# A change to a kernel

A Trainium2 kernel in Tile. Each change is traced through the code before it is run; then its result is given, and at the end why.

## The inputs

From the reference program:

~~~python
D_MODEL = 1024
BATCH = 1
SEQ = 2048
DEPTH = 1
D_MIX = D_MODEL
RWKV_WIDTH = D_MIX // 2
RWKV_HEAD_DIM = 64
RWKV_HEADS = RWKV_WIDTH // RWKV_HEAD_DIM
DECAY_LORA = 64
ICLR_LORA = 64
GATE_LORA = 128
GLA_V_WIDTH = D_MIX - RWKV_WIDTH
GLA_HEADS = 4
GLA_DV = GLA_V_WIDTH // GLA_HEADS
GLA_DK = GLA_DV // 2
GLA_K_WIDTH = GLA_HEADS * GLA_DK
GLA_GATE_LORA = 16
GLA_TAU = 16.0
GLA_CHUNK = 16
N_GROUPS = 4
EXPERTS_PER_GROUP = 8
N_EXPERTS = N_GROUPS * EXPERTS_PER_GROUP
TOP_K = 2
D_EXPERT = 512
MOE_BLOCK = 128
RMS_EPS = 1e-6
RWKV_GN_EPS = 64e-5
RWKV_SPLITS = (RWKV_WIDTH, RWKV_WIDTH, RWKV_WIDTH, DECAY_LORA, DECAY_LORA, ICLR_LORA, ICLR_LORA, GATE_LORA)
GLA_SPLITS = (GLA_K_WIDTH, GLA_K_WIDTH, GLA_V_WIDTH, GLA_GATE_LORA, GLA_GATE_LORA, GLA_V_WIDTH)
RWKV_COLS = sum(RWKV_SPLITS)
D_IN_PROJ = RWKV_COLS + sum(GLA_SPLITS)
kernel_name = 'bidir_hybrid_rwkv7_gla_hmoe'
~~~

The reference program's inputs, by name, type and shape:

~~~text
x: float32 [1, 2048, 1024]
ln1_w: float32 [1, 1024]
w_in: float32 [1, 1024, 3488]
rw_mu: float32 [1, 1920]
rw_w0_f: float32 [1, 512]
rw_w2_f: float32 [1, 64, 512]
rw_w0_b: float32 [1, 512]
rw_w2_b: float32 [1, 64, 512]
rw_a0_f: float32 [1, 512]
rw_a2_f: float32 [1, 64, 512]
rw_a0_b: float32 [1, 512]
rw_a2_b: float32 [1, 64, 512]
rw_g2: float32 [1, 128, 512]
rw_k_k: float32 [1, 512]
rw_k_a: float32 [1, 512]
rw_r_k: float32 [1, 8, 64]
rw_ln_w: float32 [1, 512]
rw_ln_b: float32 [1, 512]
gla_gw2_f: float32 [1, 16, 256]
gla_gb_f: float32 [1, 256]
gla_gw2_b: float32 [1, 16, 256]
gla_gb_b: float32 [1, 256]
gla_norm_w: float32 [1, 512]
w_out: float32 [1, 1024, 1024]
ln2_w: float32 [1, 1024]
moe_w_coarse: float32 [1, 1024, 4]
moe_b_coarse: float32 [1, 4]
moe_w_fine: float32 [1, 1024, 32]
moe_b_fine: float32 [1, 32]
moe_w_gate: float32 [1, 32, 1024, 512]
moe_w_up: float32 [1, 32, 1024, 512]
moe_w_down: float32 [1, 32, 512, 1024]
ln_f_w: float32 [1024]
~~~

## The kernel

This version passes the check below. Parts that the changes do not touch are left out, as marked.

~~~python
import math
from contextlib import ExitStack, nullcontext
import concourse.bass as bass
import concourse.tile as tile
from concourse import mybir
from concourse._compat import with_exitstack
from concourse.masks import make_identity
F32 = mybir.dt.float32
F16 = mybir.dt.float16
F32R = mybir.dt.float32r
I32 = mybir.dt.int32
AF = mybir.ActivationFunctionType
ALU = mybir.AluOpType
AX = mybir.AxisListType
PSUM = bass.MemoryType.PSUM
DRAM = bass.MemoryType.DRAM
T = 2048
D = 1024
NT = T // 128
CH = 64
NCH = T // CH
NP = 4
# ... lines 23 to 29 left out
NV = sum(n for _, n in VECS)
# ... lines 31 to 36 left out
def tile_kernel(ctx, tc, I, out, dbg=None, stop=99):
    nc = tc.nc
    V, S, G, P = nc.vector, nc.scalar, nc.gpsimd, nc.tensor
    dram = ctx.enter_context(tc.tile_pool(name="dram", bufs=1, space=DRAM))
    const = ctx.enter_context(tc.tile_pool(name="const", bufs=1))
# ... lines 42 to 44 left out
    sBG = dram.tile([NT, 128, 2, NP, 128], F32, name="sBG")
    sVT = dram.tile([NT, 128, 512], F32, name="sVT")
    sY = dram.tile([NT, 128, NP, 128], F32, name="sY")
    sW = dram.tile([NP, 2, 2, 64, 1024], F32, name="sW")
    sQ = dram.tile([NP, 2, 2, 64, 1024], F32, name="sQ")
    sLT = dram.tile([8, 128, 4, 256], F16, name="sLT")
    sGQ = dram.tile([NT, 128, 4, 256], F32, name="sGQ")
    sGV = dram.tile([NT, 128, 512], F32, name="sGV")
    sGL = dram.tile([64, T], F32, name="sGL")
    sGM = dram.tile([128, 4, NT, 2], F32, name="sGM")
    sOG = dram.tile([NT, 128, 4, 128], F32, name="sOG")
    sGO = dram.tile([NT, 128, 512], F32, name="sGO")
    sX2 = dram.tile([NT, 128, D], F32, name="sX2")
    sH = dram.tile([T, 2 * D], F16, name="sH")
    sT = dram.tile([2048 + 128, 32], I32, name="sT")
    sYb = dram.tile([2 * T, D], F32, name="sYb")
    idf = const.tile([128, 128], F32, name="idf")
    make_identity(nc, idf)
    bones = const.tile([128, 128], F32, name="bones")
    V.memset(bones, 0.0)
# ... lines 65 to 70 stand in the diff
    kks = const.tile([128, NP], F32, name="kks")
    hm = const.tile([128, 15], F32, name="hm")
    hw0 = const.tile([128, 2, NP], F32, name="hw0")
    ha0 = const.tile([128, 2, NP], F32, name="ha0")
    hka = const.tile([128, NP], F32, name="hka")
    oka = const.tile([128, NP], F32, name="oka")
    nwg = const.tile([128, 4], F32, name="nwg")
    VC = lambda nme, i=0: vec[:, VOFF[nme] + i:VOFF[nme] + i + 1]
    VS = lambda nme, n: vec[:, VOFF[nme]:VOFF[nme] + n]
    def rsqrt(pool, ss, scale, eps):
        v = pool.tile([128, 1], F32, name="rsv")
        y = pool.tile([128, 1], F32, name="rsy")
        u = pool.tile([128, 1], F32, name="rsu")
        V.tensor_scalar(v, ss, scale, eps, op0=ALU.mult, op1=ALU.add)
        S.activation(y, v, AF.Sqrt)
        V.reciprocal(y, y)
        V.scalar_tensor_tensor(u, y, v, y, op0=ALU.mult, op1=ALU.mult)
        V.tensor_scalar(u, u, -0.5, 1.5, op0=ALU.mult, op1=ALU.add)
        V.tensor_tensor(y, y, u, op=ALU.mult)
        return y
    pool = lambda name, bufs=1, **kw: tc.tile_pool(name=name, bufs=bufs, reuse_waits="tile", **kw)
# ... lines 92 to 95 left out
    xh = big.tile([128, 8, T], F16, name="xh")
    xl = big.tile([128, 8, T], F16, name="xl")
    def split(wh, wl, src):
        S.activation(wh, src, AF.Copy, scale=SW)
        V.scalar_tensor_tensor(wl, src, SW, wh, op0=ALU.mult, op1=ALU.subtract)
    def weights(c0, wh, wl, n=128):
        for q in range(2):
            wr = wp.tile([128, 512], F32, name="wr", bufs=3).rearrange("p (k c) -> p k c", c=128)
            nc.sync.dma_start(wr[:, :, :n], I["w_in"][0, q * 512:(q + 1) * 512, c0:c0 + n].rearrange("(k p) c -> p k c", p=128))
            split(wh[:, 4 * q:4 * q + 4, 0:n], wl[:, 4 * q:4 * q + 4, 0:n], wr[:, :, :n])
    wsh = wp.tile([128, 4, 8, 128], F16, name="wsh", bufs=1)
    wsl = wp.tile([128, 4, 8, 128], F16, name="wsl", bufs=1)
    place = iter(range(1 << 20))
    def halves(c0):
        i = next(place) % 4
        weights(c0, wsh[:, i], wsl[:, i])
        return wsh[:, i], wsl[:, i]
    def block(wt, j):
        ps = pp.tile([128, 512], F32, name="ip")
        o = slice(j * 512, (j + 1) * 512)
        for i, (w, xx) in enumerate(((wt[0], xh), (wt[0], xl), (wt[1], xh))):
# ... lines 117 to 121 left out
    def pull(gen, n=1):
        for _ in range(n):
# ... lines 124 to 130 left out
    def stream(cts, fin):
        wts = [halves(ct * 128) for ct in cts]
        old = None
        for j in range(5):
            pf, qt = [], []
            for i in range(3):
                if j < 4:
                    p = lo.tile([128, 514], F32, name=f"pf{i}", bufs=2)
                    q = pch.tile([128, 512], F32, name=f"ch{i}")
                    ps = yield from block(wts[i], j)
                    S.activation(p[:, 1:513], ps, AF.Copy, scale=IS2)
                    S.activation(q, ps, AF.Identity, scale=oms[:, cts[i]:cts[i] + 1])
                    if j == 0:
                        G.memset(p[:, 0:1], 0.0)
                    else:
                        G.tensor_copy(p[:, 0:1], old[0][i][:, 512:513])
                    pf.append(p)
                    qt.append(q)
                if j > 0:
                    po, qo = old[0][i], old[1][i]
                    if j < 4:
                        G.tensor_copy(po[:, 513:514], pf[i][:, 1:2])
                    else:
                        G.memset(po[:, 513:514], 0.0)
# ... lines 155 to 189 left out
        S.activation(z, z, AF.Tanh, scale=0.5)
        V.tensor_scalar(z, z, 0.5, 0.5, op0=ALU.mult, op1=ALU.add)
        for pi in range(NP):
            ps = pm.tile([128, 512], F32, name="ms")
# ... lines 194 to 208 left out
        nc.scalar.dma_start(l1b, bass.AP(tensor=I["ln1_w"].tensor, offset=I["ln1_w"].offset, ap=[[0, 128], [1, D]]))
# ... lines 210 to 242 left out
                pv = pm.tile([128, 512], F32, name="ms")
# ... lines 244 to 256 left out
        for _ in L0:
# ... lines 258 to 264 left out
        pz = pm.tile([128, 512], F32, name="ms")
# ... lines 266 to 272 left out
        V.tensor_scalar(L, L, 0.5, 0.5, op0=ALU.mult, op1=ALU.add)
        V.tensor_tensor_scan(L, rmask, L, 0.0, op0=ALU.mult, op1=ALU.add)
# ... lines 275 to 324 left out
        pt = pm.tile([128, 4, 128], F32, name="ms")
# ... lines 326 to 330 left out
    def inverse(d, pi, go):
# ... lines 332 to 364 left out
        src = (go, qq[0])
        yield
        yield
        for i in range(2):
            yield
            ps = pm.tile([128, 16, 32], F32, name="ms")
# ... lines 371 to 376 left out
            src = (z, qq[1])
# ... lines 378 to 389 left out
            ps = pm.tile([128, 512], F32, name="ms")
# ... lines 391 to 397 left out
            ps = pm.tile([128, 512], F32, name="ms")
# ... lines 399 to 433 left out
        for pi in range(NP):
# ... lines 435 to 459 left out
        G.tensor_tensor(kf, kf, kb, op=ALU.add)
        V.scalar_tensor_tensor(kf, kf, VC("rw_r_k", pi), r[:, o], op0=ALU.mult, op1=ALU.mult)
        pb = pm.tile([128, 512], F32, name="ms")
# ... lines 463 to 467 left out
    for u, (pi, bi, d) in enumerate(units):
        if bi == 0 and d == 0:
            gos.append([sa.tile([128, 16, 32], F32, name=f"go{z}") for z in range(2)])
# ... lines 471 to 502 left out
    def decays(j, pd):
# ... lines 504 to 512 left out
            pz = pd.tile([128, 512], F32, name="ms")
# ... lines 514 to 517 left out
        S.activation(A_, A_, AF.Exp, scale=-1.0)
        yield
        S.activation(A_, A_, AF.Ln, bias=1.0)
        yield
        for i, (tl, d) in enumerate(un):
# ... lines 523 to 526 left out
            if d == 0:
                V.tensor_copy(gmx[:, i, :, 1], a3[:, :, 127])
                src = a3
            else:
                V.tensor_scalar(gmx[:, i, :, 1], a3[:, :, 127], -1.0, None, op0=ALU.mult)
                G.tensor_tensor(b, b, a, op=ALU.subtract)
                src = b3
            V.tensor_copy(gmx[:, i, :, 0], src[:, :, 63])
            V.tensor_tensor(b3, src, gmx[:, i, :, 0:1].to_broadcast([128, 4, 128]), op=ALU.subtract)
# ... lines 536 to 538 left out
        for i in range(4):
            S.activation(A_[:, i], B_[:, i], AF.Exp, scale=1.0 / 16)
            S.activation(B_[:, i], B_[:, i], AF.Exp, scale=-1.0 / 16)
            yield
    nxt = decays(0, pm)
    for _ in A:
        pull(nxt)
    for _ in nxt:
# ... lines 547 to 551 left out
    wcol = const.tile([128, NT, 2], F32, name="wcol")
    ovl = const.tile([1, 3, 64], I32, name="ovl")
    bcast = lambda a, n: bass.AP(tensor=a.tensor, offset=a.offset, ap=[[0, 128], [1, n]])
# ... lines 555 to 561 left out
    ps2 = pp2.enter_context(pool("ps2", 2, space=PSUM))
# ... lines 563 to 570 left out
    cur = {}
    def vload(s):
        res = []
        for d in range(2):
# ... lines 575 to 578 left out
            res.append(z)
        return res
    cur["uv"] = vload(0)
    for d in range(2):
        G.memset(cur["uv"][d][BR[d]], 0.0)
    def chain(s):
        last, second = s == NCH - 1, s >= NCH // 2
        ar, bt, uv = [], [], cur["uv"]
        tb = cl.tile([128, 8, 128], F32, name="tb")
        for d in range(2):
# ... lines 589 to 593 left out
            ar.append(z)
            eng.dma_start(tb[BR[d]], sG[d][c, BR[d]])
            if not last:
                z = cl.tile([128, 8, 64], F32, name=f"bt{d}")
                eng.dma_start(z, sBT[d][c].rearrange("p q (h k) -> p (q h) k", h=2))
                bt.append(z)
        if not last:
            cur["uv"] = vload(s + 1)
        if s % 2 == 0:
            cur["y"] = cq.tile([128, 2, NP, 128], F32, name="yt")
            if second:
                cur["l"] = cy.tile([128, 2, NP, 128], F32, name="yl")
                for d in range(2):
                    nc.scalar.dma_start(cur["l"][:, d], sY[chunk(d, s) // 2])
        yt = cur["y"]
        col = lambda d: slice(64 * (chunk(d, s) % 2), 64 * (chunk(d, s) % 2) + 64)
        bank = lambda n="xu": [ps2.tile([128, 4, 64], F32, name=n) for _ in range(2)]
        HD = [(hf, d) for hf in range(2) for d in range(2)]
        px = bank()
        for i in range(4):
            for hf, d in HD:
# ... lines 615 to 621 stand in the diff
        def yhalf(st):
            for q in range(NP):
                for d in range(2):
                    for hh in range(2):
                        h, o = 2 * q + hh, py[d][64 * hh:64 * hh + 64, q, :]
                        if st == 0:
                            with tc.issue_after(first[d, hh]) if (d, hh) in first else nullcontext():
                                m = P.matmul(o, uv[d][:, h, :], ar[d][:, h, 64:128], start=(d, hh) not in first, stop=False,
                                             skip_group_check=True)
                            first.setdefault((d, hh), m.ins)
# ... lines 632 to 634 left out
        if not last:
            for d in range(2):
                G.tensor_tensor(cur["uv"][d][BR[d]], uv[d][BR[d]], fd[BR[d], :, fcol(d, s)].unsqueeze(2).to_broadcast([64, 8, 64]), op=ALU.mult)
        yield
        pu = bank()
        for i in range(4):
            for hf, d in HD:
                h = 4 * hf + i
                P.matmul(pu[hf][BR[d], i, :], tb[BR[d], h, 0:64], xs[BR[d], h, :], start=True, stop=True)
        for hf in range(2):
            S.activation(uv[0][BR[0], 4 * hf:4 * hf + 4, :], pu[hf][BR[0]], AF.Copy)
            V.tensor_copy(uv[1][BR[1], 4 * hf:4 * hf + 4, :], pu[hf][BR[1]])
        yield
        if not last:
# ... lines 649 to 653 left out
            for hf, d in HD:
                o = cur["uv"][d][BR[d], 4 * hf:4 * hf + 4, :]
# ... lines 656 to 658 left out
        for d in range(2):
            o = yt[:, d, :, col(d)]
            if second:
                V.tensor_tensor(o, py[d], cur["l"][:, d, :, col(d)], op=ALU.add)
            else:
                S.activation(o, py[d], AF.Copy)
# ... lines 665 to 668 left out
    def post(s, yt):
# ... lines 670 to 675 left out
            pm = ps2.tile([128, 512], F32, name="ms")
# ... lines 677 to 680 left out
            pv = ps2.tile([128, 512], F32, name="ms")
# ... lines 682 to 686 left out
        S.activation(sq, sq, AF.Exp, scale=-0.5)
        yield
        V.tensor_tensor(y2, y2, sq, op=ALU.mult)
        for pi in range(NP):
            V.tensor_scalar(yt[:, :, pi, :], yt[:, :, pi, :], VC("rw_ln_w", pi), VC("rw_ln_b", pi), op0=ALU.mult, op1=ALU.add)
        yield
        for d in range(2):
            G.tensor_tensor(y2[:, d], y2[:, d], bg[:, d, 1], op=ALU.add)
            V.tensor_tensor(y2[:, d], y2[:, d], bg[:, d, 0], op=ALU.mult)
            todo.append((chunk(d, s) // 2, yt[:, d]))
# ... lines 697 to 700 left out
    def gla_in():
# ... lines 702 to 712 left out
            vs = wp.tile([128, 512], F32, name="wr", bufs=3)
# ... lines 714 to 722 left out
        wts = [halves(1920 + 256 * ai + 128 * tl) for tl, ai in cols]
# ... lines 724 to 728 left out
                    qs = wp.tile([128, 512], F32, name="wr", bufs=3)
# ... lines 730 to 737 left out
        for j in range(4):
            nxt = decays(j + 1, ps2) if j < 3 else iter(())
# ... lines 740 to 758 left out
        V.tensor_tensor(gf[f, lo_], gmid[f, hi_], gmid[f, lo_], op=ALU.subtract)
        V.tensor_tensor(gf[f, lo_], gf[f, lo_], gend[f, lo_], op=ALU.add)
        V.tensor_tensor(gf[b, hi_], gmid[b, lo_], gmid[b, hi_], op=ALU.subtract)
        V.tensor_tensor(gf[b, hi_], gf[b, hi_], gend[b, lo_], op=ALU.subtract)
        S.activation(gf, gf, AF.Exp, scale=1.0 / 16)
# ... lines 764 to 769 left out
            pk = ps2.tile([128, 4, 128], F32, name="ms")
# ... lines 771 to 779 left out
            pu = ps2.tile([128, 4, 128], F32, name="ms")
# ... lines 781 to 794 left out
                vl = wp.tile([128, 512], F32, name="wr", bufs=3)
# ... lines 796 to 801 left out
        for t in range(VH, NT - 1):
# ... lines 803 to 805 left out
    def gla_out():
        gw = pgl.enter_context(pool("gw", 2, side="right"))
        gps = pgl.enter_context(pool("gps", 2, space=PSUM, side="right"))
        ones = gw.tile([128, 128], F32, name="ones", bufs=1)
        V.memset(ones, 1.0)
        mF = gw.tile([128, 128], F32, name="mF", bufs=1)
        mB = gw.tile([128, 128], F32, name="mB", bufs=1)
        G.affine_select(out=mF, in_=ones, pattern=[[1, 128]], compare_op=ALU.is_ge, fill=0.0, base=0, channel_multiplier=-1)
        G.affine_select(out=mB, in_=ones, pattern=[[-1, 128]], compare_op=ALU.is_ge, fill=0.0, base=0, channel_multiplier=1)
        St, gf = gla["St"], gla["gf"]
        gl2 = {}
        def load(c):
            qk = gw.tile([128, 4, 256], F32, name="qk", bufs=3)
            nc.sync.dma_start(qk, sGQ[c])
            vt = gw.tile([128, 4, 128], F32, name="vf", bufs=3)
            nc.scalar.dma_start(vt, sGV[c].rearrange("p (h v) -> p h v", v=128))
            gl2[c] = qk, vt
        def scores(c):
            if c < NT - 1:
                V.tensor_tensor(St[b, c], St[b, c], St[b, c + 1], op=ALU.add)
                V.tensor_tensor(St[b, c], St[b, c], gf[b, c + 1].unsqueeze(2).to_broadcast([64, 4, 128]), op=ALU.mult)
            qk, vt = gl2.pop(c)
# ... lines 828 to 835 left out
            ab = gw.tile([128, 4, 128], F32, name="w1", bufs=1)
            V.tensor_tensor(at, pf, mF[:, None, :].to_broadcast([128, 4, 128]), op=ALU.mult)
            V.tensor_tensor(ab, pb, mB[:, None, :].to_broadcast([128, 4, 128]), op=ALU.mult)
            V.tensor_tensor(at, at, ab, op=ALU.add)
            gl2[c] = qk, vt, at
        def mixed(c):
            qk, vt, at = gl2.pop(c)
            if c % 2 == 1:
                gl2["o"] = gw.tile([128, 2, 512], F32, name="o2")
            po = ps2.tile([128, 4, 128], F32, name="ms")
# ... lines 846 to 851 left out
            S.activation(gl2["o"][:, c % 2], po2, AF.Copy)
            gl2[c] = gl2["o"], sq
        def normed(c):
            o2, sq = gl2.pop(c)
            if c % 2 == 1:
                gl2["r"] = gw.tile([128, 2, 512], F32, name="r2", bufs=1)
            r2 = gl2["r"]
            pv = ps2.tile([128, 512], F32, name="ms")
            P.matmul(pv, ones, sq, start=True, stop=True)
            V.tensor_scalar(r2[:, c % 2], pv, 1.0 / 128, 1e-6, op0=ALU.mult, op1=ALU.add)
            if c % 2 == 0:
                S.activation(r2, r2, AF.Ln)
                S.activation(r2, r2, AF.Exp, scale=-0.5)
                for q in range(2):
                    og = gw.tile([128, 512], F32, name="w3")
                    nc.sync.dma_start(og, sOG[c + q].rearrange("p h t -> p (h t)"))
                    V.tensor_tensor(o2[:, q], o2[:, q], r2[:, q], op=ALU.mult)
                    V.tensor_tensor(o2[:, q], o2[:, q], og, op=ALU.mult)
                nc.scalar.dma_start(sGO[c:c + 2].rearrange("c p x -> p c x"), o2)
        load(NT - 1)
        for j in range(NT + 2):
            if j < NT:
                scores(NT - 1 - j)
                yield
            if 0 < j <= NT:
                mixed(NT - j)
                yield
            if j > 1:
                normed(NT + 1 - j)
                yield
# ... lines 882 to 894 stand in the diff
            pxs.close()
            q1 = p4.enter_context(pool("q1", side="right"))
            woh = q1.tile([128, 8, D], F16, name="woh")
            wol = q1.tile([128, 8, D], F16, name="wol")
            emp = q1.tile([128, 32], I32, name="emp")
            G.memset(emp, 4 * T)
            nc.sync.dma_start(sT.rearrange("(p a) e -> p a e", p=128), emp[:, None, :].to_broadcast([128, NSLOT // 128, 32]))
            def out_weights():
                for k in range(8):
                    wr = q1.tile([128, D], F32, name="wor", bufs=2)
# ... lines 905 to 907 left out
            wrt = q1.tile([128, 8, 36], F32, name="wrt")
            nc.scalar.dma_start(wrt[:, :, 0:4], I["moe_w_coarse"][0].rearrange("(k p) c -> p k c", p=128))
            nc.scalar.dma_start(wrt[:, :, 4:36], I["moe_w_fine"][0].rearrange("(k p) c -> p k c", p=128))
            for k in range(8):
                V.tensor_scalar(wrt[:, k, :], wrt[:, k, :], VC("ln2_w", k), None, op0=ALU.mult)
            brt = q1.tile([128, 36], F32, name="brt")
            nc.scalar.dma_start(brt[:, 0:4], bcast(I["moe_b_coarse"], 4))
            nc.scalar.dma_start(brt[:, 4:36], bcast(I["moe_b_fine"], 32))
            l2b = q1.tile([128, D], F32, name="l2b")
# ... lines 917 to 924 stand in the diff
            G.affine_select(out=trih, in_=oneh, pattern=[[1, 128]], compare_op=ALU.is_ge, fill=0.0, base=-1, channel_multiplier=-1)
            V.memset(cnt, 0.0)
            F.append(gla_out())
            W.append(out_weights())
    while F or W:
        pull_all(F)
        pull_all(W)
    pgl.close()
    pgb.close()
    cx = p3.enter_context(pool("cx"))
    qs = p4.enter_context(pool("qs", 2, space=PSUM, side="right"))
    q2 = p4.enter_context(pool("q2", 2, side="right"))
    qr = p4.enter_context(pool("qr", 2, side="right"))
    sTf = sT.rearrange("s (e o) -> (s e) o", o=1)
    scat = []
    WT = 10
    GRP = (4, 4, 4, 2, 2)
    GR4 = max(GRP)
    ends = [sum(GRP[:i + 1]) for i in range(len(GRP))]
    if stop <= 2:
        nc.sync.dma_start(dbg["sMX"], sGO.rearrange("c p (h t) -> c p h t", h=4))
# ... lines 946 to 971 stand in the diff
            V.tensor_tensor(fs4[:, j], f[:, j].rearrange("p (g e) -> p e g", e=8),
                            og[:, j][:, None, :].to_broadcast([128, 8, 4]), op=ALU.mult)
        fs = qr.tile([128, GR4, 8], F32, name="fs")[:, 0:g]
# ... lines 975 to 1026 stand in the diff
            return ps2.tile([128, 512], F32, name="ms")[:, 0:n]
        return ps2.tile([128, 4, 64], F32, name=("xu", "yo")[next(spl) % 2]).rearrange("p a b -> p (a b)")[:, 0:n]
    order = []
    def outproj(t, yr):
        pos = len(order)
        order.append(t)
        gx = q2.tile([128, 4, 128], F32, name="gx", bufs=3)
        nc.sync.dma_start(gx, sGO[t].rearrange("p (h t) -> p h t", t=128))
        xt = q2.tile([128, D], F32, name="xo", bufs=3)
        nc.scalar.dma_start(xt, I["x"][0, t * 128:(t + 1) * 128, :])
        mh = q2.tile([128, 8, 128], F16, name="mh", bufs=3)
        ml = q2.tile([128, 8, 128], F16, name="ml", bufs=3)
        for z, o in ((gx, slice(4, 8)), (yr, slice(0, 4))):
            S.activation(mh[:, o], z, AF.Copy, scale=LSC)
            V.scalar_tensor_tensor(ml[:, o], z, LSC, mh[:, o], op0=ALU.mult, op1=ALU.subtract)
        ks = list(range(4, 8)) + list(range(4))
        for n in range(2):
            ps = qs.tile([128, 512], F32, name="po")
            for i, (a, w) in enumerate(((mh, woh), (ml, woh), (mh, wol))):
                for j, k in enumerate(ks):
# ... lines 1047 to 1049 left out
        cur["st"].append(nc.sync.dma_start(sX2[t], xt).ins)
        hT = q2.tile([128, 8, 128], F32, name="hT", bufs=HTB)
        for hf in range(2):
            pt = ps2.tile([128, 4, 128], F32, name="ms")
            for k in range(4):
                P.transpose(pt[:, k, :], xt[:, (hf * 4 + k) * 128:(hf * 4 + k + 1) * 128], idf)
            S.activation(hT[:, hf * 4:hf * 4 + 4, :], pt, AF.Copy)
        h2 = q2.tile([128, D], F32, name="h2")
        ss = q2.tile([128, 1], F32, name="ss")
        S.activation(h2, xt, AF.Square, accum_out=ss)
        rs = rsqrt(q2, ss, 1.0 / D, 1e-6)
        yield
        pl_ = small(36)
        for k in range(8):
            P.matmul(pl_, hT[:, k, :], wrt[:, k, :], start=(k == 0), stop=(k == 7))
        gi = next(i for i, z in enumerate(ends) if pos < z)
        t0 = ends[gi] - GRP[gi]
        if pos == t0:
            cur["lg"] = qr.tile([128, GR4, 36], F32, name="lg")
        V.scalar_tensor_tensor(cur["lg"][:, pos - t0, :], pl_, rs, brt, op0=ALU.mult, op1=ALU.add)
        if pos == ends[gi] - 1:
            routes.append(route(t0, cur["lg"][:, 0:GRP[gi]], GRP[gi]))
        V.scalar_tensor_tensor(h2, xt, rs, l2b, op0=ALU.mult, op1=ALU.mult)
        hh = q2.tile([128, 2, D], F16, name="hh")
        S.activation(hh[:, 0], h2, AF.Copy, scale=SW)
        V.scalar_tensor_tensor(hh[:, 1], h2, SW, hh[:, 0], op0=ALU.mult, op1=ALU.subtract)
        nc.sync.dma_start(sH[t * 128:(t + 1) * 128, :], hh.rearrange("p a d -> p (a d)"))
    def tiles():
        while len(order) < NT:
            if todo:
                yield from outproj(*todo.pop(0))
            yield
    cur["st"] = []
    todo, posts, routes, B = [], [post(NCH // 2 + 1, cur["y"])], [], tiles()
    for s in range(NCH // 2 + 2, NCH):
        cur["s"] = s
        for _ in chain(s):
            pull(B)
            pull_all(posts)
            pull_all(routes)
        if s % 2:
            posts.append(post(s, cur["y"]))
    cur["s"], cur["st"] = NCH, []
    while posts:
        pull_all(posts)
    p3.close()
    p5, p6 = ExitStack(), ExitStack()
    m1_ = p5.enter_context(pool("m1"))
    mp = {"wq": p6.enter_context(pool("wq", 4)), "wsp": [p6.enter_context(pool("wsp", 6))] * 6}
    wpl = iter(range(1 << 20))
    def weights_of(e, res, dyn=False):
        for i, (nme, kt) in enumerate((("moe_w_gate", 4), ("moe_w_up", 4), ("moe_w_down", 2))):
            src = I[nme][0, e] if not dyn else I[nme][0, bass.ds(e, 1)].rearrange("o k f -> (o k) f")
            for c in range(2):
                wr = mp["wq"].tile([128, 2048], F32, name="wr")
                nc.sync.dma_start(wr.rearrange("p (k f) -> p k f", k=kt),
                                  src[c * kt * 128:(c + 1) * kt * 128, :].rearrange("(k p) f -> p k f", p=128))
                whl = mp["wsp"][next(wpl) % len(mp["wsp"])].tile([128, 2, 2048], F16, name="whl")
                wh, wl = whl[:, 0], whl[:, 1]
                for q in range(2):
                    o = slice(1024 * q, 1024 * q + 1024)
                    split(wh[:, o], wl[:, o], wr[:, o])
                    yield
                res.append(tuple(z.rearrange("p (k f) -> p k f", k=kt) for z in (wh, wl)))
    wts = []
    W = weights_of(0, wts)
    while not pull(B):
        pull_all(routes)
        if len(order) >= WT and cur["st"]:
            with tc.issue_after(cur["st"].pop()):
# ... lines 1120 to 1125 stand in the diff
    p4.close()
    if stop <= 4:
        nc.sync.dma_start(dbg["sX2"], sX2)
        nc.sync.dma_start(dbg["sT"], sT)
        nc.sync.dma_start(dbg["wcol"], wcol)
        return
    ASC = 16.0
    if True:
        mw = p5.enter_context(pool("mw", 2, side="right"))
        ms = p5.enter_context(pool("ms", 2, space=PSUM))
# ... lines 1136 to 1157 stand in the diff
        ysc = []
        def scatter(dst, ix, src, bound):
            ins = G.indirect_dma_start(out=dst, out_offset=bass.IndirectOffsetOnAxis(ap=ix, axis=0), in_=src, in_offset=None,
                                       bounds_check=bound, oob_is_err=False)
            for o in ysc:
                tc.declare_no_dep(ins.ins, o.ins, reason="rows of different places")
            ysc.append(ins)
        def gather(tk, tk2=None):
            xg = mw.tile([128, 2 * D], F16, name="xg")
            G.indirect_dma_start(out=xg, out_offset=None, in_=sH[:, :], in_offset=bass.IndirectOffsetOnAxis(ap=tk, axis=0))
            if tk2 is None:
                return xg, None
            x2 = mw.tile([32, 2 * D], F16, name="xg2")
            G.indirect_dma_start(out=x2, out_offset=None, in_=sH[:, :], in_offset=bass.IndirectOffsetOnAxis(ap=tk2, axis=0))
            return xg, x2
        def expert(wts, xs, sc, sc2=None):
            xg, x2 = xs
            nt = 128 if x2 is None else 160
            hT = mw.tile([128, 2, 8, 160], F16, name="hTm")
            for a in range(2):
                for kq in range(2):
                    pt = ms.tile([128, 4, 160], F16, name="tr")
# ... lines 1180 to 1185 left out
                    ins = S.activation(o, pt[:, :, 0:nt], AF.Copy) if a == 0 else V.tensor_copy(o, pt[:, :, 0:nt])
                last["AV"[a]] = ins.ins
                yield
            ah = mw.tile([128, 4, 160], F16, name="ah")
            al = mw.tile([128, 4, 160], F16, name="al")
            for m in range(4):
                pg = ms.tile([128, 2, 160], F32, name="gu")
                for i in range(2):
                    j = 0
                    for a, hf in ((0, 0), (0, 1), (1, 0)):
                        for k in range(8):
                            P.matmul(pg[:, i, 0:nt], wts[2 * i + k // 4][a][:, k % 4, m * 128:(m + 1) * 128], hT[:, hf, k, 0:nt],
# ... lines 1198 to 1200 left out
                S.activation(sg[:, 0:nt], pg[:, 0, 0:nt], AF.Silu, scale=IS2)
                V.scalar_tensor_tensor(sg[:, 0:nt], pg[:, 1, 0:nt], IS2 * ASC, sg[:, 0:nt], op0=ALU.mult, op1=ALU.mult)
                last["A"] = S.activation(ah[:, m, 0:nt], sg[:, 0:nt], AF.Copy).ins
                last["V"] = V.tensor_tensor(al[:, m, 0:nt], sg[:, 0:nt], ah[:, m, 0:nt], op=ALU.subtract).ins
# ... lines 1205 to 1207 left out
            for n in range(2):
                pd = ms.tile([128, 512], F32, name="dn")
                j = 0
                for a, b in ((ah, 0), (al, 0), (ah, 1)):
                    for m in range(4):
                        P.matmul(pd, a[:, m, 0:128], wts[4 + m // 2][b][:, m % 2, n * 512:(n + 1) * 512], start=(j == 0), stop=(j == 11))
                        j += 1
                if n == 0:
                    last["A"] = S.activation(ym[:, 0:512], pd, AF.Copy, scale=dn).ins
                else:
                    last["V"] = V.tensor_scalar(ym[:, 512:1024], pd, dn, None, op0=ALU.mult).ins
                yield
            scatter(sYb[:, :], sc, ym, 2 * T - 1)
            if x2 is not None:
                pd = ms.tile([128, 256], F32, name="dr", bufs=1)
                j = 0
                for a, b in ((ah, 0), (al, 0), (ah, 1)):
                    for m in range(4):
                        for n in range(4):
                            P.matmul(pd[32 * n:32 * n + 32, :], a[:, m, 128:160], wts[4 + m // 2][b][:, m % 2, n * 256:(n + 1) * 256],
# ... lines 1228 to 1230 left out
                S.activation(yr, pd, AF.Copy, scale=dn)
                scatter(sY4, sc2, yr, 8 * T - 1)
            yield
        def overflow():
            nbk = m1_.tile([128, 32], F32, name="nbk")
            V.memset(nbk, 0.0)
            for j in range((T - CAP + 127) // 128):
                V.scalar_tensor_tensor(nbk, cnt, float(CAP + 128 * j), nbk, op0=ALU.is_gt, op1=ALU.add)
            on32 = m1_.tile([128, 32], F32, name="on32")
            V.memset(on32, 1.0)
            pend = m1_.tile([128, 32], F32, name="pend")
            V.tensor_tensor_scan(pend, on32, nbk, 0.0, op0=ALU.mult, op1=ALU.add)
            iob = m1_.tile([128, 64], F32, name="iob")
            G.iota(iob, pattern=[[1, 64]], base=0, channel_multiplier=0, allow_small_or_imprecise_dtypes=True)
            le = mp["wq"].tile([128, 2048], F32, name="wr")[0:1].rearrange("p (a b) -> p a b", b=32)
            V.tensor_tensor(le, pend[0:1, None, :].to_broadcast([1, 64, 32]), iob[0:1, :].unsqueeze(2).to_broadcast([1, 64, 32]),
                            op=ALU.is_le)
            ov = m1_.tile([1, 3, 64], F32, name="ov")
            V.tensor_reduce(ov[:, 0, :], le, axis=AX.X, op=ALU.add)
            V.tensor_scalar(ov[:, 0, :], ov[:, 0, :], 31.0, None, op0=ALU.min)
            V.tensor_tensor(le, le, nbk[0:1, None, :].to_broadcast([1, 64, 32]), op=ALU.mult)
            V.tensor_reduce(ov[:, 1, :], le, axis=AX.X, op=ALU.add)
            V.tensor_tensor(ov[:, 1, :], iob[0:1, :], ov[:, 1, :], op=ALU.subtract)
            V.tensor_scalar(ov[:, 1, :], ov[:, 1, :], 128.0, float(CAP), op0=ALU.mult, op1=ALU.add)
            V.tensor_scalar(ov[:, 1, :], ov[:, 1, :], float(NSLOT - 128), None, op0=ALU.min)
            V.tensor_copy(ov[:, 2, :], pend[0:1, 31:32].to_broadcast([1, 64]))
# ... lines 1257 to 1269 stand in the diff
            wts = nxt
            if e == 3:
                overflow()
        p6.close()
        fx = p5.enter_context(pool("fx"))
        xr = []
        lfb = fx.tile([128, D], F32, name="lfb")
        nc.sync.dma_start(lfb, bcast(I["ln_f_w"], D))
        for t in range(0, NT, 2):
            xr.append(fx.tile([128, 2, D], F32, name=f"xr{t}"))
            load = nc.sync.dma_start(xr[-1], sX2[t:t + 2].rearrange("t p d -> p t d"))
        with ExitStack() as p7:
            mp["wq"] = p7.enter_context(pool("wqo", 2))
            mp["wsp"] = [p7.enter_context(pool("wspo", 6))]
            with tc.issue_after(load.ins):
                nbr = nc.values_load(ovl[0:1, 2, 0:1], min_val=0, max_val=63)
            with tc.For_i(0, nbr, 1) as iv:
                er = nc.values_load(ovl[0:1, 0, bass.ds(iv, 1)], min_val=0, max_val=31)
                br = nc.values_load(ovl[0:1, 1, bass.ds(iv, 1)], min_val=0, max_val=NSLOT - 128)
                ido = mw.tile([128, 1], I32, name="ido")
                nc.sync.dma_start(ido, sT[bass.ds(br, 128), bass.ds(er, 1)])
                tko = mw.tile([128, 1], I32, name="tko")
                tokens(tko, ido)
                wts = []
                for _ in weights_of(er, wts, True):
                    pass
                for _ in expert(wts, gather(tko), ido):
                    pass
        f2 = p5.enter_context(pool("f2", 3))
        def summed(t):
            yt = f2.tile([128, 2, D], F32, name="yf", bufs=6)
            nc.sync.dma_start(yt, sYk[:, t * 128:(t + 1) * 128, :].rearrange("k p d -> p k d"))
            xt = xr[t // 2][:, t % 2, :]
            V.scalar_tensor_tensor(xt, yt[:, 0], wcol[:, order.index(t), 0:1], xt, op0=ALU.mult, op1=ALU.add)
            V.scalar_tensor_tensor(xt, yt[:, 1], wcol[:, order.index(t), 1:2], xt, op0=ALU.mult, op1=ALU.add)
# ... lines 1305 to 1312 left out
        for t in range(NT):
# ... lines 1314 to 1317 left out
        finish(NT - 1, *old)
# ... lines 1319 to 1323 left out
_OUTS = [((1, T, D), 'float32')]
def kernel(**inputs):
# ... lines 1326 to 1337 left out
    for i, (shape, dtype) in enumerate(_OUTS):
        dt = _mybir.dt.from_np(_np.dtype(dtype))
        outs.append(nc.dram_tensor(f"out_{i}_dram", shape, dt, kind="ExternalOutput").ap())
# ... lines 1341 to 1344 left out
~~~

## The check

Each version is built for the chip and then run in the instruction-level simulator with its race detector on. The run must end, and the outputs must be finite and agree with the reference within bounds. A version can fail by a data race, a semaphore race, a deadlock, NaN or inf, wrong values, a read of memory that it has not written, or a refusal by the build. The simulator fills memory that was never written with NaN and refuses most reads of bytes that still belong to an earlier tile. Tile gives a tile its slot at its first write; tiles of one tag take their slots in the order in which the code first writes them, while other ready work may be reordered; a deadlock over slots is found when the kernel is built.

## Change 1, to the kernel above

~~~diff
--- before.py
+++ after.py
@@ -65,6 +65,8 @@
     V.memset(bones[0:64, 0:64], 1.0)
     V.memset(bones[64:128, 64:128], 1.0)
     cnt = const.tile([128, 32], F32, name="cnt")
+    lst = const.tile([128, 2, 32], F32, name="lst")
+    idt = const.tile([128, NT, 2], I32, name="idt")
     fdec = const.tile([128, 2, NP, NCH + 1], F32, name="fdec")
     vec = const.tile([128, NV], F32, name="vec")
     oms = const.tile([128, 15], F32, name="oms")
@@ -615,7 +617,7 @@
                 h = 4 * hf + i
                 P.matmul(px[hf][BR[d], i, :], ar[d][:, h, 0:64], uv[d][:, h, :], start=True, stop=True)
         xs = cw.tile([128, 8, 64], F32, name="xs")
-        S.activation(xs[:, 0:4], px[0], AF.Copy)
+        cur["m"] = S.activation(xs[:, 0:4], px[0], AF.Copy).ins
         V.tensor_copy(xs[:, 4:8], px[1])
         py = bank("yo")
         first = {}
@@ -882,13 +884,15 @@
     def pull_all(gens):
         while gens and pull(gens[0]):
             gens.pop(0)
-    FP = (3, 1)
+    FP, WP = (3, 1), (0, 1, 2, 3)
     F, W = [gla_in()], []
     for s in range(NCH // 2 + 2):
-        for _ in chain(s):
+        for i, _ in enumerate(chain(s)):
             for _ in range(FP["gla" in cur]):
                 pull_all(F)
-            pull_all(W)
+            if W and i in WP:
+                with tc.issue_after(cur["m"]):
+                    pull_all(W)
             if F or "gla" in cur:
                 continue
             cur["gla"] = 1
@@ -917,8 +921,20 @@
             nc.scalar.dma_start(l2b, bcast(I["ln2_w"], D))
             io32 = q1.tile([128, 32], F32, name="io32")
             G.iota(io32, pattern=[[1, 32]], base=0, channel_multiplier=0, allow_small_or_imprecise_dtypes=True)
-            idt = q1.tile([128, NT, 2], I32, name="idt")
             G.iota(idt, pattern=[[128, NT], [T, 2]], base=0, channel_multiplier=1)
+            idh_ = q1.tile([128, 2, NT], F16, name="idh_")
+            for k in range(2):
+                for o in range(2):
+                    G.iota(idh_[:, k, o::2], pattern=[[128 - 256 * o, NT // 2]], base=T * k + 128 * (NT // 2 - o), channel_multiplier=0,
+                           allow_small_or_imprecise_dtypes=True)
+            pcol = q1.tile([128, 256], F16, name="pcol")
+            G.iota(pcol[:, 0:128], pattern=[[1, 128]], base=0, channel_multiplier=0, allow_small_or_imprecise_dtypes=True)
+            G.iota(pcol[:, 128:256], pattern=[[0, 4], [1, 32]], base=128, channel_multiplier=0, allow_small_or_imprecise_dtypes=True)
+            prow = q1.tile([128, 2], F32, name="prow")
+            G.iota(prow[:, 0:1], pattern=[[0, 1]], base=0, channel_multiplier=1, allow_small_or_imprecise_dtypes=True)
+            for n in range(4):
+                G.iota(prow[32 * n:32 * n + 32, 1:2], pattern=[[0, 1]], base=128, channel_multiplier=1, allow_small_or_imprecise_dtypes=True)
+            V.memset(lst, 0.0)
             oneh = q1.tile([128, 128], F16, name="oneh")
             V.memset(oneh, 1.0)
             trih = q1.tile([128, 128], F16, name="trih")
@@ -946,26 +962,21 @@
         p3.close()
         pp2.close()
         return
-    def first_max(src, mx, io, n, w, g):
+    def first_max(src, mx, io, n, w, g, ix):
         eq = qr.tile([128, GR4, 8], F32, name="eq")[:, 0:g, 0:n]
         V.tensor_tensor(eq, src, mx.unsqueeze(2).to_broadcast([128, g, n]), op=ALU.is_lt)
         V.scalar_tensor_tensor(eq, eq, 64.0, io[:, None, 0:n].to_broadcast([128, g, n]), op0=ALU.mult, op1=ALU.add)
-        ix = qr.tile([128, GR4], F32, name=f"ix{w}")[:, 0:g]
         V.tensor_reduce(ix, eq, axis=AX.X, op=ALU.min)
         oh = qr.tile([128, GR4, 8], F32, name=f"oh{w}")[:, 0:g, 0:n]
         V.tensor_tensor(oh, io[:, None, 0:n].to_broadcast([128, g, n]), ix.unsqueeze(2).to_broadcast([128, g, n]), op=ALU.is_equal)
-        return oh, ix
+        return oh
     def route(t0, lg, g):
         bc = lambda z, n: z.unsqueeze(2).to_broadcast([128, g, n])
         c, f = lg[:, :, 0:4], lg[:, :, 4:36]
         cm = qr.tile([128, GR4], F32, name="cm")[:, 0:g]
         V.tensor_reduce(cm, c, axis=AX.X, op=ALU.max)
-        ec = qr.tile([128, GR4, 4], F32, name="ec")[:, 0:g]
-        V.tensor_tensor(ec, c, bc(cm, 4), op=ALU.subtract)
-        S.activation(ec, ec, AF.Exp)
-        pg = qr.tile([128, GR4], F32, name="pg")[:, 0:g]
-        V.tensor_reduce(pg, ec, axis=AX.X, op=ALU.add)
-        og, gi = first_max(c, cm, io32, 4, 0, g)
+        gi = qr.tile([128, GR4], F32, name="gi")[:, 0:g]
+        og = first_max(c, cm, io32, 4, 0, g, gi)
         yield
         fs4 = qr.tile([128, GR4, 8, 4], F32, name="fs4")[:, 0:g]
         for j in range(g):
@@ -975,52 +986,71 @@
         V.tensor_reduce(fs, fs4, axis=AX.X, op=ALU.add)
         m1 = qr.tile([128, GR4], F32, name="m1")[:, 0:g]
         m2 = qr.tile([128, GR4], F32, name="m2")[:, 0:g]
+        ix = qr.tile([128, 2, GR4], F32, name="ix")[:, :, 0:g]
         V.tensor_reduce(m1, fs, axis=AX.X, op=ALU.max)
-        o1, i1 = first_max(fs, m1, io32, 8, 1, g)
+        o1 = first_max(fs, m1, io32, 8, 1, g, ix[:, 0])
         V.scalar_tensor_tensor(fs, o1, -3.0e38, fs, op0=ALU.mult, op1=ALU.add)
         V.tensor_reduce(m2, fs, axis=AX.X, op=ALU.max)
-        o2, i2 = first_max(fs, m2, io32, 8, 2, g)
-        yield
+        first_max(fs, m2, io32, 8, 2, g, ix[:, 1])
+        yield
+        V.scalar_tensor_tensor(ix, gi[:, None, :].to_broadcast([128, 2, g]), 8.0, ix, op0=ALU.mult, op1=ALU.add)
+        oh = qr.tile([128, 2, GR4, 32], F16, name="OH")[:, :, 0:g]
+        V.tensor_tensor(oh, io32[:, None, None, :].to_broadcast([128, 2, g, 32]), ix.unsqueeze(3).to_broadcast([128, 2, g, 32]),
+                        op=ALU.is_equal)
+        ob = qr.tile([128, GR4, 32], F16, name="ob")[:, 0:g]
+        V.tensor_tensor(ob, oh[:, 0], oh[:, 1], op=ALU.add)
+        pp_ = small((g + 1) * 32).rearrange("p (g e) -> p g e", e=32)
+        for j in range(g + 1):
+            for i in range(min(j + 1, g)):
+                P.matmul(pp_[:, j], trih if i == j else oneh, ob[:, i], start=(i == 0), stop=(i == min(j, g - 1)))
+        rh = qr.tile([128, 2, GR4, 2, 32], F16, name="rh")[:, :, 0:g]
+        V.tensor_tensor(rh[:, :, :, 0, :], oh, idh_[:, :, t0:t0 + g].unsqueeze(3).to_broadcast([128, 2, g, 32]), op=ALU.mult)
+        V.tensor_scalar(rh[:, :, :, 1, :], oh, prow[:, 0:1], None, op0=ALU.mult)
+        ps_ = qr.tile([128, GR4, 32], F32, name="pos")[:, 0:g]
+        V.tensor_tensor(ps_, pp_[:, 0:g], cnt[:, None, :].to_broadcast([128, g, 32]), op=ALU.add)
+        V.tensor_tensor(cnt, cnt, pp_[:, g], op=ALU.add)
+        yield
+        tp = qr.tile([128, 2, GR4, 32], F32, name="tp", bufs=1)[:, :, 0:g]
+        V.tensor_tensor(tp, oh, ps_[:, None].to_broadcast([128, 2, g, 32]), op=ALU.mult)
+        px = qr.tile([128, 2, GR4], F32, name="px")[:, :, 0:g]
+        V.tensor_reduce(px, tp, axis=AX.X, op=ALU.add)
+        pq = [small(64) for _ in range(2)]
+        for k in range(2):
+            for j in range(g):
+                q = qr.tile([128, 256], F16, name="q", bufs=GR4)
+                V.tensor_scalar(q, pcol, px[:, k, j:j + 1], None, op0=ALU.is_equal)
+                for a in range(2):
+                    P.matmul(pq[a], q[:, 128 * a:128 * a + 128], rh[:, k, j].rearrange("p a b -> p (a b)"),
+                             start=(k + j == 0), stop=(k == 1 and j == g - 1))
+        for a in range(2):
+            for i in range(2):
+                V.tensor_tensor(lst[:, a], lst[:, a], pq[a][:, 32 * i:32 * i + 32], op=ALU.add)
+        yield
+        V.scalar_tensor_tensor(px, px, 32.0, ix, op0=ALU.mult, op1=ALU.add)
+        pi_ = (m1_ if t0 + g == NT else qr).tile([128, 2, GR4], I32, name="pi")[:, :, 0:g]
+        V.tensor_copy(pi_, px)
+        places.extend((pi_[:, k, j:j + 1], order[t0 + j], k) for k in range(2) for j in range(g))
+        ec = qr.tile([128, GR4, 4], F32, name="ec")[:, 0:g]
+        V.tensor_tensor(ec, c, bc(cm, 4), op=ALU.subtract)
         V.tensor_tensor(m2, m2, m1, op=ALU.subtract)
+        S.activation(ec, ec, AF.Exp)
         S.activation(m2, m2, AF.Exp)
+        pg = qr.tile([128, GR4], F32, name="pg")[:, 0:g]
+        V.tensor_reduce(pg, ec, axis=AX.X, op=ALU.add)
         V.scalar_tensor_tensor(pg, m2, 1.0, pg, op0=ALU.add, op1=ALU.mult)
         V.reciprocal(wcol[:, t0:t0 + g, 0], pg)
         V.tensor_tensor(wcol[:, t0:t0 + g, 1], wcol[:, t0:t0 + g, 0], m2, op=ALU.mult)
-        oh = []
-        for ix in (i1, i2):
-            V.scalar_tensor_tensor(ix, gi, 8.0, ix, op0=ALU.mult, op1=ALU.add)
-            o = qr.tile([128, GR4, 32], F16, name=f"OH{len(oh)}")[:, 0:g]
-            V.tensor_tensor(o, io32[:, None, :].to_broadcast([128, g, 32]), bc(ix, 32), op=ALU.is_equal)
-            oh.append(o)
-        ob = qr.tile([128, GR4, 32], F16, name="ob")[:, 0:g]
-        V.tensor_tensor(ob, oh[0], oh[1], op=ALU.add)
-        pp_ = small(2 * g * 32).rearrange("p (a g e) -> p a g e", a=2, g=g)
-        P.matmul(pp_[:, 0], trih, ob, start=True, stop=True)
-        P.matmul(pp_[:, 1], oneh, ob, start=True, stop=True)
-        ps_ = qr.tile([128, GR4, 32], F32, name="pos")[:, 0:g]
-        for j in range(g):
-            V.tensor_tensor(ps_[:, j], pp_[:, 0, j], cnt, op=ALU.add)
-            V.tensor_tensor(cnt, cnt, pp_[:, 1, j], op=ALU.add)
-        yield
-        places = []
-        for k, ix in enumerate((i1, i2)):
-            tp = qr.tile([128, GR4, 32], F32, name="tp")[:, 0:g]
-            V.tensor_tensor(tp, ps_, oh[k], op=ALU.mult)
-            px = qr.tile([128, GR4], F32, name="px")[:, 0:g]
-            V.tensor_reduce(px, tp, axis=AX.X, op=ALU.add)
-            V.scalar_tensor_tensor(px, px, 32.0, ix, op0=ALU.mult, op1=ALU.add)
-            pi_ = qr.tile([128, GR4], I32, name=f"pi{k}")[:, 0:g]
-            V.tensor_copy(pi_, px)
-            places.append(pi_)
-        yield
-        for k, pi_ in enumerate(places):
-            for j in range(g):
-                ins = G.indirect_dma_start(out=sTf, out_offset=bass.IndirectOffsetOnAxis(ap=pi_[:, j:j + 1], axis=0),
-                                           in_=idt[:, order[t0 + j], k:k + 1], in_offset=None)
-                for o in scat:
-                    tc.declare_no_dep(ins.ins, o.ins, reason="places of different tokens")
-                scat.append(ins)
-                yield
+        yield
+        while places and t0 + g < NT:
+            place()
+            yield
+    places = []
+    def place():
+        pi_, t, k = places.pop(0)
+        ins = G.indirect_dma_start(out=sTf, out_offset=bass.IndirectOffsetOnAxis(ap=pi_, axis=0), in_=idt[:, t, k:k + 1], in_offset=None)
+        for o in scat:
+            tc.declare_no_dep(ins.ins, o.ins, reason="places of different tokens")
+        scat.append(ins)
     spl = iter(range(1 << 20))
     def small(n):
         if cur["s"] < NCH:
@@ -1120,6 +1150,14 @@
                 pull(W, 2)
     while routes:
         pull_all(routes)
+    assert order == [NT // 2 + i // 2 if i % 2 == 0 else NT // 2 - 1 - i // 2 for i in range(NT)]
+    em = m1_.tile([128, 2, 32], F32, name="em")
+    for a in range(2):
+        V.tensor_scalar(em[:, a], cnt, prow[:, a:a + 1], 4.0 * T, op0=ALU.is_le, op1=ALU.mult)
+    ids = m1_.tile([128, 2, 32], I32, name="ids")
+    V.tensor_tensor(ids, lst, em, op=ALU.add)
+    tks = m1_.tile([128, 2, 32], I32, name="tks")
+    V.tensor_scalar(tks, ids, T - 1, None, op0=ALU.bitwise_and)
     for _ in W:
         pass
     pp2.close()
@@ -1136,22 +1174,13 @@
         mp["wsp"] += [p6.enter_context(pool("wsp2", 8))] * 8
         idh = m1_.tile([128, 128], F16, name="idh")
         V.tensor_copy(idh, idf)
-        idm = m1_.tile([128, 32], I32, name="idm")
-        nc.sync.dma_start(idm, sT[0:128, :])
-        idr = m1_.tile([128, 32], I32, name="idr")
-        for n in range(4):
-            nc.sync.dma_start(idr[32 * n:32 * n + 32, :], sT[128:160, :])
-        tkm = m1_.tile([128, 32], I32, name="tkm")
-        tkr = m1_.tile([32, 32], I32, name="tkr")
         def tokens(dst, src):
             V.tensor_scalar(dst, src, T - 1, None, op0=ALU.bitwise_and)
-        tokens(tkm, idm)
-        tokens(tkr, idr[0:32, :])
         qtr = m1_.tile([128, 1], I32, name="qtr")
         for n in range(4):
             G.memset(qtr[32 * n:32 * n + 32, :], n)
         idq = m1_.tile([128, 32], I32, name="idq")
-        V.tensor_scalar(idq, idr, 4, None, op0=ALU.mult)
+        V.tensor_scalar(idq, ids[:, 1], 4, None, op0=ALU.mult)
         V.tensor_tensor(idq, idq, qtr.to_broadcast([128, 32]), op=ALU.add)
         sYk = sYb.rearrange("(k t) d -> k t d", k=2)
         sY4 = sYb.rearrange("r (q c) -> (r q) c", q=4)
@@ -1257,13 +1286,15 @@
             V.tensor_copy(ovl, ov)
         last = {}
         PL = (0, 1, 2, 2, 2, 2, 1, 1, 2)
-        xs = gather(tkm[:, 0:1], tkr[:, 0:1])
+        xs = gather(tks[:, 0, 0:1], tks[0:32, 1, 0:1])
+        while places:
+            place()
         for e in range(32):
             nxt, W = [], iter(())
             xe = xs
             if e < 31:
-                xs, W = gather(tkm[:, e + 1:e + 2], tkr[:, e + 1:e + 2]), weights_of(e + 1, nxt)
-            for i, _ in enumerate(expert(wts, xe, idm[:, e:e + 1], idq[:, e:e + 1])):
+                xs, W = gather(tks[:, 0, e + 1:e + 2], tks[0:32, 1, e + 1:e + 2]), weights_of(e + 1, nxt)
+            for i, _ in enumerate(expert(wts, xe, ids[:, 0, e:e + 1], idq[:, e:e + 1])):
                 if i > 0:
                     with tc.issue_after(last["A"]), tc.issue_after(last["V"]):
                         pull(W, PL[i])
~~~

### Trace

1. Hunks in the diff's order.
 - `const` gains `lst` [128,2,32] F32 and takes over `idt` from `q1`.
 - `cur["m"]` records the ScalarE copy into `xs`.
 - `pull_all(W)` now runs only for `i in WP`, inside `tc.issue_after(cur["m"])`.
 - `q1` gains `idh_`, `pcol` and `prow`; `lst` is zeroed.
 - `first_max` takes `ix` from its caller; `route` is rewritten with tags `ix`, `OH`, `rh`, `tp`, `q`, `pi` and PSUM `pp_` and `pq`.
 - `places` and `place()` are added at function level.
 - `em`, `ids` and `tks` are made in `m1_` before `p4.close()`.
 - The loads `idm` and `idr` go; `gather`, `expert` and `idq` use `tks` and `ids`.

2. Name check: the early line `place = iter(range(1 << 20))` feeds `next(place) % 4` in `halves`, and `def place():` rebinds that same local. Can `halves` run afterwards? The printed callers are `stream` and `gla_in`. The `def` executes after `while F or W:`, with `gla_in` drained before that, and `stream` serves the input phase still earlier. The later weights go through `weights_of`, which uses `wpl`. So the rebinding meets no later printed caller.

3. `issue_after(cur["m"])`: is the key set before use? `W` is non-empty only after `W.append(out_weights())`, which happens inside a chain step, and `cur["m"]` is assigned in each chain before the printed yields. The edge ties later ScalarE work to an earlier ScalarE instruction, which points forward in trace order. No cycle arises. Anything left over is drained by `while F or W`.

4. Constants. `idh_`, o=0: base T*k+1024, step 128, giving tiles 8, 9, ..., 15. o=1: step 128-256 = -128, base T*k+128*7, giving 7, 6, ..., 0. The assert wants order 8, 7, 9, 6, .... `post(17)` appends 17//2 = 8, then the other direction's tile 7, which agrees if `chunk` mirrors `s`. The largest value, 2048+1920 = 3968, is a multiple of 128 and exact in F16. `prow[:, 1]` is written per quadrant with base 128 and multiplier 1. The intended value is 128 + (p mod 32), provided the channel counts from the slice's start. That convention is not printed and the Trainium skill does not say.

5. `pp_` for g=4: `small(160)`, at most 256 columns in the late form and 512 in the early one. j=0: i=0, trih, start and stop. j=2: i=0 oneh with start, i=1 oneh, i=2 trih with stop. j=4: i=0..3 all oneh, stop at i=min(4,3)=3. Do the repeated starts in one bank destroy anything? The groups run one after the other, and the Trainium skill (PSUM page) states that a start clears bits over the bank, not data. Finished columns stay. For g=2, j=2 stops at i=1. `ps_` is read with the old `cnt`, then `cnt` is updated; both are on VectorE, with the WAR tracked by Tile. The result is the same prefix count as the old per-tile loop.

6. `pq`: two `small(64)` tiles hold open groups at the same time. Do they share a bank? Early, they take the two `ms` slots; late, `spl` alternates `xu` and `yo`. They are separate tiles, and the PSUM tile is padded to a bank. Start is only at k+j==0, stop only at k=1, j=g-1. For g=4 that is eight accumulating matmuls per tile, each with 64 columns. No yield stands between the first write and the `lst` adds, so no other generator is interleaved there. Could another generator hold an `ms` slot across a yield? `outproj` reads `pt` at once and `pl_` without a yield between. The lines of `post` around `pm` and `pv` are partly left out, so this cannot be fully closed there.

7. `q` with `bufs=GR4` is 4 slots for 8 tiles. The fifth write waits for two matmuls already traced. `tp` with one buffer waits for the previous group's `px` reduce, also earlier. Routes are pulled through `gens[0]`, hence one after another. No circular wait.

8. Meaning of `lst`. For a token with expert e and position p, `q[:, p]` is 1 and the `rh` row holds tile base plus partition in column e. Both 32-column halves are added into `lst[:, a]`. Another expert at the same p contributes in its own column only. Positions are unique per expert, so each cell receives one token. Columns 128..255 of `pcol` repeat 128..159 four times, so `lst[32n+r, 1]` is position 128+r, as the old four `idr` loads gave. Positions beyond 159 match nothing and stay in `sT` for the overflow loop.

9. Empty cells. `em` = 8192 where `cnt <= prow`, and `lst` is 0 there, so `ids` is 8192 = the old `emp` fill 4*T. `tks` = 8192 & 2047 = 0, a legal gather row; the scatter bound 4095 drops 8192. `idq` = 32768+n is above 16383 and is dropped too. All integers are under 2^24, which the Trainium skill (VectorE page) gives as the limit of exact integers.

10. Operand legality. `lst` and `cnt` adds take one PSUM input each. GpSimd takes no PSUM operand. The four-axis `oh`, `rh` and `tp` operands have three free dims, which fits the 3-D patterns if partitions are counted apart. The [P,1] scalars `prow` and `px` are F32. Matmul operands are F16 with N of 32 or 64.

11. Lifetimes. Groups 0 to 3 keep `pi` in `qr` and drain `places` inside `route`. The last group (t0=14, g=2) puts `pi` in `m1_` and leaves four entries for `while places`, after `p4` closes. `idt` is in `const`, so the late scatters read live bytes. Is `m1_` bound by then? Tiles 14 and 15 enter `todo` through `post(31)`, appended after the last chain, and `B` is pulled for them only after `m1_` is made. `prow` is in `q1` and its last reader `em` precedes `p4.close()`. `lg` is now read later, at the fifth pull, for `ec`. Its slot is next needed two groups on, many pulls later even for groups 3 and 4, since tiles 14 and 15 come only after the chains.

12. Removed waits. The `idm` and `idr` loads waited for every scatter into `sT`. The new readers use `lst` and `cnt`, whose writers are VectorE instructions Tile tracks. `sT` is still read in the overflow loop after the last scatters are traced, and only scatter-scatter pairs are declared free; those name different rows.

13. Space: the main additions are about 4 KiB in `qr` (`rh` 2 KiB, `q` 2 KiB) and under 1 KiB in `q1`. The total cannot be formed from the printed lines.

14. Weighing: no step reached a failure. Open are the iota channel convention, space, and the left-out lines of `post`. The riskiest new access is the late scatter through `pi_`, closed by `(m1_ if t0 + g == NT else qr)` and by `idt` in `const`. The forecast is a pass.

Verdict before the run: it passes the check (chance of passing: 77 in 100).

### Result

The version passed the check.

## Why change 1 passed

A near version deadlocked:

~~~text
DeadlockException: Deadlock detected!
Tile q_16181 (needed by I-16182, InstTensorScalarPtr from kernel.py::1022) is waiting for a slot of tag 'q' (without tag= or offset=, a tile's tag is its name) of pool 'qr' (bufs=4); all of that tag's slots are held by q_16173, q_16175, q_16177, q_16179.
Tile xo_17898 (needed by I-17899, InstDMACopy from kernel.py::1067) is waiting for a slot of tag 'xo' (without tag= or offset=, a tile's tag is its name) of pool 'q2' (bufs=3); all of that tag's slots are held by xo_17450, xo_17560, xo_17679.
[cut]
~~~

From that version to this one:

~~~diff
--- before.py
+++ after.py
@@ -1015,16 +1015,15 @@
         px = qr.tile([128, 2, GR4], F32, name="px")[:, :, 0:g]
         V.tensor_reduce(px, tp, axis=AX.X, op=ALU.add)
-        pq = small(128).rearrange("p (a b) -> p a b", a=2)
-        qs_ = []
+        pq = [small(64) for _ in range(2)]
         for k in range(2):
             for j in range(g):
                 q = qr.tile([128, 256], F16, name="q", bufs=GR4)
                 V.tensor_scalar(q, pcol, px[:, k, j:j + 1], None, op0=ALU.is_equal)
-                qs_.append((q, rh[:, k, j].rearrange("p a b -> p (a b)")))
+                for a in range(2):
+                    P.matmul(pq[a], q[:, 128 * a:128 * a + 128], rh[:, k, j].rearrange("p a b -> p (a b)"),
+                             start=(k + j == 0), stop=(k == 1 and j == g - 1))
         for a in range(2):
-            for i, (q, z) in enumerate(qs_):
-                P.matmul(pq[:, a], q[:, 128 * a:128 * a + 128], z, start=(i == 0), stop=(i == len(qs_) - 1))
-        for i in range(2):
-            V.tensor_tensor(lst, lst, pq[:, :, 32 * i:32 * i + 32], op=ALU.add)
+            for i in range(2):
+                V.tensor_tensor(lst[:, a], lst[:, a], pq[a][:, 32 * i:32 * i + 32], op=ALU.add)
         yield
         V.scalar_tensor_tensor(px, px, 32.0, ix, op0=ALU.mult, op1=ALU.add)
~~~

The tightest place is the `q` tag in `route`: `bufs=GR4` gives 4 slots, and for g=4 eight tiles are written.

Code: each `V.tensor_scalar(q, pcol, ...)` is followed at once by its only two readers, `P.matmul(pq[a], ...)` for a=0 and 1. The fifth `q` therefore waits only for matmuls already traced.

The near version wrote all eight `q` into `qs_`, ran all matmuls of a=0, then all of a=1. The first `q` was released only after its a=1 matmul. That matmul stood behind the a=0 matmul of the fifth `q` on TensorE, which needed the slot itself. The message shows the outcome: a `q` tile waits while four others hold every slot of tag `q` in `qr`. The `xo` line is likely a follow-on.

Interleaving both halves leaves two accumulation groups open. The PSUM skill page's rule is that a start clears the written bits of the whole bank in the quadrants written. In one shared tile, the a=1 start would clear the bits of a=0, and its next matmul would overwrite (not run). `pq = [small(64) for _ in range(2)]` makes two tiles, each padded to a bank, so neither start reaches the other.

On a chip. No chip run of this version is shown, and a pass in the simulator leaves that open.

The trace in hindsight. Step 7 decided it: "The fifth write waits for two matmuls already traced" is what the near version lacked. Step 6 closed the bank question with two separate tiles.

Step 11 is false in "tiles 14 and 15 enter `todo` through `post(31)`". By the assert, positions 14 and 15 of `order` are tiles 15 and 0. The conclusion about `m1_` stands, since those two come from the last post. The last sentence of step 11, on `lg`, holds for positions 14 and 15.

The pass settles, for the simulator, three open doubts: the start-relative `prow` iota of step 4, the `ms` slots shared with `post` in step 6, and the space of step 13. Step 4 leaned on the unprinted `chunk`, and step 6 on left-out lines of `post`.

To carry over. When a loop writes more tiles of one tag than it has slots, check that each tile's last reader is issued before the write that needs its slot back. If this interleaves two matmul accumulation groups that each have their own start, check that they lie in different PSUM banks or in different quadrants.
